# A change to a kernel

A Trainium2 kernel in Tile. Each change is traced through the code before it is run; then its result is given, and at the end why.

## The inputs

From the reference program:

~~~python
D_MODEL = 1024
BATCH = 1
SEQ = 2048
DEPTH = 1
CHUNK = 64
RET_HEADS = 4
RET_HEAD_DIM = D_MODEL // 8
RET_WIDTH = RET_HEADS * RET_HEAD_DIM
POOL_WINDOWS = (2, 4, 8, 16)
POOL_GROUPS = len(POOL_WINDOWS)
POOL_GROUP_DIM = D_MODEL // 8
POOL_WIDTH = POOL_GROUPS * POOL_GROUP_DIM
MIX_WIDTH = RET_WIDTH + POOL_WIDTH
IN_WIDTH = 4 * RET_WIDTH + POOL_WIDTH
D_FF = ((8 * D_MODEL // 3 + 127) // 128) * 128
CONV_WIDTH = 3
ROPE_BASE = 10000.0
LN_EPS = 1e-5
RMS_EPS = 1e-6
DEEPNORM_ALPHA = (2.0 * DEPTH) ** 0.25
DEEPNORM_BETA = (8.0 * DEPTH) ** -0.25
kernel_name = "hybrid_retention_pool_convffn_deepnorm"
_drawn_inputs = setup_inputs
def setup_inputs(seed: int = 0) -> dict:
    key = jax.random.key(seed)
    ks = jax.random.split(key, 20)
    f32 = jnp.float32
    L = DEPTH
    x = jax.random.normal(ks[0], (BATCH, SEQ, D_MODEL), f32)
    sd = D_MODEL ** -0.5
    w_qk = jax.random.normal(ks[1], (L, D_MODEL, 2 * RET_WIDTH), f32) * sd
    w_v = jax.random.normal(ks[2], (L, D_MODEL, RET_WIDTH), f32) * sd * DEEPNORM_BETA
    w_g = jax.random.normal(ks[3], (L, D_MODEL, RET_WIDTH), f32) * sd
    w_p = jax.random.normal(ks[4], (L, D_MODEL, POOL_WIDTH), f32) * sd * DEEPNORM_BETA
    w_in = jnp.concatenate([w_qk, w_v, w_g, w_p], axis=-1)
    w_pool = jax.random.normal(ks[5], (L, POOL_GROUPS, POOL_GROUP_DIM, POOL_GROUP_DIM), f32) * POOL_GROUP_DIM ** -0.5
    pool_scale = 1.0 + 0.1 * jax.random.normal(ks[6], (L, POOL_WIDTH), f32)
    w_out = jax.random.normal(ks[7], (L, MIX_WIDTH, D_MODEL), f32) * MIX_WIDTH ** -0.5 * DEEPNORM_BETA
    ln1_g = 1.0 + 0.05 * jax.random.normal(ks[8], (L, D_MODEL), f32)
    ln1_b = 0.02 * jax.random.normal(ks[9], (L, D_MODEL), f32)
    w_up = jax.random.normal(ks[10], (L, D_MODEL, 2 * D_FF), f32) * sd * DEEPNORM_BETA
    conv_w = jax.random.normal(ks[11], (L, CONV_WIDTH, D_FF), f32) * CONV_WIDTH ** -0.5
    conv_b = 0.02 * jax.random.normal(ks[12], (L, D_FF), f32)
    w_down = jax.random.normal(ks[13], (L, D_FF, D_MODEL), f32) * D_FF ** -0.5 * DEEPNORM_BETA
    ln2_g = 1.0 + 0.05 * jax.random.normal(ks[14], (L, D_MODEL), f32)
    ln2_b = 0.02 * jax.random.normal(ks[15], (L, D_MODEL), f32)
    return {"x": x, "w_in": w_in, "w_pool": w_pool, "pool_scale": pool_scale, "w_out": w_out,
            "ln1_g": ln1_g, "ln1_b": ln1_b, "w_up": w_up, "conv_w": conv_w, "conv_b": conv_b,
            "w_down": w_down, "ln2_g": ln2_g, "ln2_b": ln2_b}
def setup_inputs(seed=0):
    import zlib
    import numpy as np
    out = dict(_drawn_inputs(seed))
    spreads = {}
    factors = {'pool_scale': 3.073, 'ln1_b': 2.852, 'conv_b': 8.0, 'ln2_b': 2.869}
    for name, (base, spread) in spreads.items():
        noise = np.random.default_rng([zlib.crc32(name.encode()), seed]).standard_normal(out[name].shape)
        drawn = base * np.exp(spread * noise) if base else spread * noise
        out[name] = __import__('jax').numpy.asarray(drawn.astype(out[name].dtype))
    for name, factor in factors.items():
        out[name] = (out[name] * factor).astype(out[name].dtype)
    return out
~~~

## The kernel

This version passes the check below. Parts that the changes do not touch are left out, as marked.

~~~python
import math
from contextlib import ExitStack
import numpy as np
import concourse.bass as bass
import concourse.tile as tile
from concourse import mybir
from concourse._compat import with_exitstack
from concourse.masks import make_identity
F32 = mybir.dt.float32
F32R = mybir.dt.float32r
AF = mybir.ActivationFunctionType
ALU = mybir.AluOpType
AX = mybir.AxisListType
P = 128
S = 2048
DM = 1024
H = 4
DFF = 2816
NF = DFF // P
KD = DM // P
KH = KD // 2
TB = 512
NB = S // TB
SB = 2 * TB
NSB = S // SB
NS = TB // P
L = 128
WINDOWS = (2, 4, 8, 16)
HALO = 16
# ... lines 30 to 34 left out
OUT_ORDER = (4, 5, 0, 1, 6, 7, 2, 3)
POOL_TILES = (0, 2)
V, Q, K, PL, G = 0, 4, 8, 12, 16
IN_PAIRS = ((V, V + 1), (V + 2, V + 3)) + tuple(
    pair for h in range(H) for pair in ((Q + h, K + h), (PL + h, G + h)))
OPERANDS = ("a11", "s2", "s1", "a12", "s3", "a22", "s4")
PRODUCTS = {
    "p1": ("a11", "b11", "y", True), "p6": ("s2", "t2", "z", False), "p5": ("s1", "t1", "w", True),
    "p2": ("a12", "b21", "y", False), "p7": ("s3", "t3", "z", False),
    "p4": ("a22", "t4", "z", False), "p3": ("s4", "b22", "w", False),
# ... lines 45 to 50 stand in the diff
    dram = ctx.enter_context(tc.tile_pool(name="dram", bufs=1, space=bass.MemoryType.DRAM))
    proj = dram.tile([5 * H, P, S], F32, name="proj")
    mixT = dram.tile([2 * H, P, S], F32, name="mixT")
    y1 = dram.tile([S, DM], F32, name="y1")
    x1T = dram.tile([NSB, 2, 2, P, KH, TB], F32, name="x1T")
    sums_in = dram.tile([NSB, 4, P, KH, TB], F32, name="sums_in")
    sums_up = dram.tile([NSB, 4, P, KH, TB], F32, name="sums_up")
# ... lines 58 to 64 stand in the diff
    def psums(ph):
        return lambda name, bufs: ph.enter_context(
            tc.tile_pool(name=name, bufs=bufs, reuse_waits="tile", space=bass.MemoryType.PSUM))
    def split(hi, lo, src):
        nc.scalar.copy(hi, src)
        nc.vector.tensor_tensor(lo, src, hi.bitcast(F32), ALU.subtract)
    def mm3(ps, l_hi, l_lo, r_hi, r_lo, start, stop, **kw):
        nc.tensor.matmul(ps, l_hi, r_hi, start=start, stop=False, **kw)
        nc.tensor.matmul(ps, l_hi, r_lo, start=False, stop=False, **kw)
        nc.tensor.matmul(ps, l_lo, r_hi, start=False, stop=stop, **kw)
    const = ctx.enter_context(tc.tile_pool(name="const", bufs=1))
    ident = const.tile([P, P], F32, name="ident")
    make_identity(nc, ident)
    neg_half = const.tile([P, 4], F32, name="neg_half")
    nc.gpsimd.memset(neg_half, -0.5)
    warm = const.tile([P, 4], F32, name="warm")
    nc.scalar.activation(warm, neg_half, AF.Sigmoid)
# ... lines 82 to 100 stand in the diff
        def sums(self, x):
            add = nc.vector.tensor_tensor
            add(x["a22"], x["a21"], x["a22"], ALU.add)
            add(x["a21"], x["a11"], x["a21"], ALU.subtract)
            add(x["a11"], x["a22"], x["a11"], ALU.subtract)
            add(x["a12"], x["a12"], x["a11"], ALU.subtract)
            return {"s1": x["a22"], "s2": x["a11"], "s3": x["a21"], "s4": x["a12"]}
        def sums_to_dram(self, sb, j):
            x = {n: self.load_x(sb, n, j) for n in ("a21", "a22", "a11", "a12")}
            for name, a in self.sums(x).items():
# ... lines 111 to 117 stand in the diff
            for name in OPERANDS:
# ... lines 119 to 140 stand in the diff
                r["t3"] = r["b12"]
                sub(r["t3"], r["b22"], r["b12"])
            elif name == "t4":
# ... lines 144 to 150 stand in the diff
                return w
            if i not in self.raw:
                self.load_w(i)
            self.sum_of_w(self.raw[i], PRODUCTS[p][1])
            split(w[:, 0, :], w[:, 1, :], self.raw[i][PRODUCTS[p][1]])
            nc.gpsimd.dma_start(kept, w.bitcast(F32))
# ... lines 157 to 172 stand in the diff
                    made.append(self.prepare(*stream[len(made)]))
                op, _, c, opens = PRODUCTS[p]
                ps, w, x = self.bank(i, c), made[at], self.ops[i // self.n_pairs][op]
                for j in range(KH):
                    k = slice(j * P, (j + 1) * P)
                    mm3(ps, w[:, 0, k], w[:, 1, k], x[:, 0, j, :], x[:, 1, j, :],
# ... lines 179 to 185 stand in the diff
                self.finish(i, p, ps)
    def row_stat_rstd(dst, var, n):
        nc.gpsimd.tensor_tensor(dst, var, neg_half[:, :n], ALU.pow)
    def load_gb(pool, g, b):
        out = []
        for src in (g, b):
            r = pool.tile([P, DM], F32, name="gb", bufs=2)
# ... lines 193 to 195 left out
    def stats(st, y, n):
        nc.vector.bn_stats(st[:, n, :], y[:, n * 512:(n + 1) * 512])
    def layernorm(wk, st, y, gb, pieces=1):
        mv = wk.tile([P, 2], F32, name="mv", bufs=2)
        nc.vector.bn_aggr(mv, st.rearrange("p a b -> p (a b)"))
        nc.vector.tensor_scalar_add(mv[:, 1:2], mv[:, 1:2], LN_EPS)
        rs = wk.tile([P, 1], F32, name="rs", bufs=2)
        row_stat_rstd(rs, mv[:, 1:2], 1)
        nc.vector.scalar_tensor_tensor(y, y, mv[:, 0:1], gb[0], ALU.subtract, ALU.mult)
        for i in range(pieces):
            c = slice(i * DM // pieces, (i + 1) * DM // pieces)
            nc.vector.scalar_tensor_tensor(y[:, c], y[:, c], rs, gb[1][:, c], ALU.mult, ALU.add)
# ... lines 208 to 221 stand in the diff
            for n in range(len(units) + 2):
                if n < len(units):
                    self.steps += [(self.prep, units[n])]
                if n >= 2:
                    self.steps += [(self.gated, units[n - 2])]
# ... lines 227 to 233 stand in the diff
                nc.sync.dma_start(dst, t[src])
        def emit(self, count, ready):
            while count > 0 and self.steps and ready(*self.steps[0][1]):
                f, (b, h) = self.steps.pop(0)
# ... lines 238 to 244 stand in the diff
            return x.unsqueeze(1).broadcast_to([P, NS, P])
        def at(self, b):
            return slice(b * TB, (b + 1) * TB)
        def rope(self, b, i, name):
            x, z = self.tile(name), self.tile("z")
# ... lines 250 to 284 stand in the diff
                                    self.over_blocks(self.qdec[:, h, :]), ALU.mult)
        def states(self, b, h):
            r, n_kv = self.r[b, h], NS if b < NB - 1 else NS - 1
            ps = self.ps()
            for s in range(n_kv):
                nc.tensor.matmul(ps[:, cols(s)], r["kd"][:, cols(s)], r["v"][:, cols(s)],
                                 start=True, stop=True)
            old = self.tile("old")
# ... lines 293 to 300 left out
                    nc.vector.scalar_tensor_tensor(after[s], r["before"][s], GAMMA_L[h],
                                                   ps[:, cols(s)], ALU.mult, ALU.add)
        def outputs(self, b, h):
            r = self.r[b, h]
            ps_o = self.ps()
            for s in range(NS):
                first = b == 0 and s == 0
                nc.tensor.matmul(ps_o[:, cols(s)], r["sc"][:, cols(s)], r["v"][:, cols(s)],
                                 start=True, stop=first)
# ... lines 310 to 324 stand in the diff
            sg = self.tile("sg")
            nc.sync.dma_start(sg, proj[G + h, :, self.at(b)])
            ps = self.ps()
            for s in range(NS):
                nc.tensor.transpose(ps[:, cols(s)], r["rn"][:, cols(s)], ident)
            nc.vector.tensor_tensor(sg, ps, sg, ALU.mult)
            nc.gpsimd.dma_start(mixT[h, :, self.at(b)], sg)
        def pooled(self, b, g):
            w, n = WINDOWS[g], HALO + TB
            pt = self.lp.tile([P, n], F32, name="pt")
# ... lines 335 to 339 left out
            cur, half = pt, 1
            while half < w:
                nxt = self.lp.tile([P, n], F32, name="pw", bufs=2)
# ... lines 343 to 345 left out
                cur, half = nxt, 2 * half
            if b == 0:
                nc.vector.tensor_tensor(cur[:, HALO:2 * HALO], cur[:, HALO:2 * HALO],
                                        self.edge[:, g, :], ALU.mult)
            nc.vector.scalar_tensor_tensor(pt[:, HALO:], cur[:, HALO:], 1.0 / w, pt[:, HALO:],
                                           ALU.mult, ALU.subtract)
# ... lines 352 to 358 stand in the diff
                if plus is None:
                    nc.scalar.copy(o, ps)
                else:
                    nc.vector.tensor_tensor(o, plus, ps, ALU.add)
                sb, col = i // len(IN_PAIRS), IN_PAIRS[i % len(IN_PAIRS)][which]
                if col >= G:
                    sg = wk.tile([P, TB], F32, name="sgm")
                    nc.scalar.activation(sg, o, AF.Sigmoid)
                    nc.vector.tensor_tensor(o, o, sg, ALU.mult)
                c = sb * SB + half * TB
                nc.gpsimd.dma_start(proj[col, :, c:c + TB], o)
            def finish(i, p, ps):
                if p in ("p6", "p5"):
                    kept[p] = wk.tile([P, TB], F32, name="kept" + p)
                    nc.scalar.copy(kept[p], ps)
                elif p == "p2":
                    out(i, 0, 0, ps)
                elif p == "p7":
                    out(i, 1, 1, ps, kept["p5"])
                elif p == "p4":
# ... lines 379 to 393 stand in the diff
                    raw = lp.tile([P, HALO + TB], F32, name="pw", bufs=2)[:, :TB]
                    nc.sync.dma_start(raw, t["w_pool_t"])
                    scale = lp.tile([P, 4], F32, name="pscale")
# ... lines 397 to 412 stand in the diff
                nc.scalar.copy(o, ps)
                nc.gpsimd.dma_start(w_pool_out[m, i, :, j, :], o)
            def ready(b, h):
                return b < 2 or here[0] >= n + 5 + 2 * h
            here, due = [0], [0.0]
# ... lines 418 to 434 stand in the diff
            st.run(hook)
    def stage_mix(light):
# ... lines 437 to 459 stand in the diff
                for s in range(NS):
                    y = big.tile([P, DM], F32, name="y", bufs=5)
                    nc.sync.dma_start(y, t["x"][b * TB + s * P:b * TB + (s + 1) * P, :])
                    ys.append(y)
                    sts.append(wk.tile([P, 2, 6], F32, name="st", bufs=2 * NS))
# ... lines 465 to 471 stand in the diff
                        x1 = wk.tile([P, KH, P], F32, name="x1")
                        nc.scalar.copy(x1, pt.rearrange("p (k i) -> p k i", k=KH))
                        nc.gpsimd.dma_start(x1T[b // 2, b % 2, kh][:, :, tok], x1)
                    nc.scalar.mul(y, y, ALPHA)
# ... lines 476 to 482 stand in the diff
                    if j < KD - 1:
                        return
                    y, c = ys[s], slice(n * 512, (n + 1) * 512)
                    nc.vector.scalar_tensor_tensor(y[:, c], y[:, c], ALPHA, ps, ALU.mult, ALU.add)
                    stats(sts[s], y, n)
                    if n == 1:
                        layernorm(wk, sts[s], y, gb)
# ... lines 490 to 503 left out
            for b in range(NB):
                at = [0]
# ... lines 506 to 515 left out
                            load_mix(b + 1, k)
            while later:
                later.pop(0)()
    def stage_up():
# ... lines 520 to 526 stand in the diff
                    nc.scalar.copy(kept[p], ps)
                elif p == "p2":
                    kept[i, "v0"] = ps
                elif p == "p7":
                    g = kept[i, "g"] = wk.tile([P, 2 + SB], F32, name="g", bufs=2)
                    nc.gpsimd.tensor_copy(g[:, :2], g_halo[:, f, :])
                    nc.vector.tensor_tensor(g[:, 2 + TB:], kept["p5"], ps, ALU.add)
                elif p == "p4":
                    kept[i, "v1"] = ps
                elif p == "p3":
                    g = kept[i, "g"]
# ... lines 538 to 544 stand in the diff
                                                   ALU.add)
                    nc.vector.scalar_tensor_tensor(z, g[:, 0:SB], conv[:, f, 0:1], z, ALU.mult,
                                                   ALU.add)
                    sg = wk.tile([P, SB], F32, name="sg3")
                    nc.scalar.activation(sg, z, AF.Sigmoid)
# ... lines 550 to 559 stand in the diff
                    st.sums_to_dram(1, i - 4)
                if i == NF - 1 and p == "p1":
                    st.load_ops(1)
            for j in range(KH):
                st.sums_to_dram(0, j)
            st.load_ops(0)
            st.run(hook)
    def stage_down():
# ... lines 568 to 645 stand in the diff
    stage_down()
def _tables():
    f32 = np.float32
    inv = (f32(10000.0) ** (-np.arange(0, P, 2, dtype=f32) / f32(P))).astype(f32)
# ... lines 650 to 653 left out
    scale = P ** -0.5
# ... lines 655 to 658 left out
    kdec = np.stack([scale * np.exp(g * (L - 1.0 - i)) for g in lg], axis=1)
# ... lines 660 to 669 left out
def _layout(a):
    def quarters(left, right):
        both = np.stack([left, right]).reshape(2, 2, KH, P, P)
        return both.transpose(1, 0, 3, 2, 4).reshape(4, P, KH * P)
    def moving(w):
        return w.reshape(-1, 2, P, w.shape[1] // 512, 512).transpose(3, 0, 2, 1, 4)
# ... lines 676 to 678 left out
    up = a["w_up"][0].reshape(DM, 2 * NF, P)
    x = a["x"][0]
    conv = np.concatenate([a["conv_w"][0], a["conv_b"]], axis=0)
    return {
# ... lines 683 to 691 stand in the diff
        "ln1_g": a["ln1_g"][0], "ln1_b": a["ln1_b"][0],
        "ln2_g": a["ln2_g"][0], "ln2_b": a["ln2_b"][0],
    }
def kernel(**inputs):
# ... lines 696 to 711 left out
~~~

## The check

Each version is built for the chip and then run in the instruction-level simulator with its race detector on. The run must end, and the outputs must be finite and agree with the reference within bounds. A version can fail by a data race, a semaphore race, a deadlock, NaN or inf, wrong values, a read of memory that it has not written, or a refusal by the build. The simulator fills memory that was never written with NaN and refuses most reads of bytes that still belong to an earlier tile. Tile gives a tile its slot at its first write; tiles of one tag take their slots in the order in which the code first writes them, while other ready work may be reordered; a deadlock over slots is found when the kernel is built. The race detector takes semaphore waits and drains, with what follows from them, as order. Queue order serves between TensorE's matmuls and transposes, except in the row-tile case below; on another engine it does not order a compute instruction's write after an earlier compute instruction's read, whatever the distance. It also counts as data races, when nothing orders them, two engines on one PSUM bank and 32-partition quadrant, reads included; two matmuls from different row tiles of one tiling mode into one bank and quadrant; and two Pool instructions in which different Q7 cores both read or both write the same 16 partitions, the cores being counted from each operand's start partition. A wait on an engine's compute instruction covers its earlier compute instructions. Most reads of SBUF or PSUM bytes last written under another tensor's name are refused, padding included.

## Change 1, to the kernel above

~~~diff
--- before.py
+++ after.py
@@ -45,6 +45,8 @@
 }
 NAMES = tuple(PRODUCTS)
 LOOK = 4
+FH = NF // 2
+UP_ORDER = tuple(f for j in range(FH) for f in (j, j + FH))
 @with_exitstack
 def hybrid_block(ctx: ExitStack, tc: tile.TileContext, t: dict):
     nc = tc.nc
@@ -58,7 +60,8 @@
     cut_in = dram.tile([len(IN_PAIRS), 7, P, 2, KH * P], F32, name="cut_in")
     cut_up = dram.tile([NF, 7, P, 2, KH * P], F32, name="cut_up")
     w_pool_out = dram.tile([2, KD // 2, P, 2, 512], F32, name="w_pool_out")
-    uT = dram.tile([NF, P, S], F32, name="uT")
+    u_ops = dram.tile([7, NSB, FH, P, TB], F32, name="u_ops")
+    w_sums = dram.tile([2, FH, P, TB], F32, name="w_sums")
     def pools(ph):
         return lambda name, bufs=1, **kw: ph.enter_context(
             tc.tile_pool(name=name, bufs=bufs, reuse_waits="tile", **kw))
@@ -82,19 +85,41 @@
     g_halo = const.tile([P, NF, 2], F32, name="g_halo")
     nc.gpsimd.memset(g_halo, 0.0)
     conv = const.tile([P, NF, 4], F32, name="conv")
+    psy = ctx.enter_context(tc.tile_pool(name="psy", bufs=2, space=bass.MemoryType.PSUM))
+    psx = [ctx.enter_context(tc.tile_pool(name=n, bufs=1, space=bass.MemoryType.PSUM))
+           for n in ("psz0", "psz1", "psw")]
+    aux = ctx.enter_context(tc.tile_pool(name="aux", bufs=3, space=bass.MemoryType.PSUM))
+    ps_pools = {"y": (psy, psy), "z": psx[:2], "w": (psx[2], psx[2])}
+    def rotating(options):
+        at = [0]
+        def new():
+            at[0] += 1
+            return options[(at[0] - 1) % len(options)]()
+        return new
+    def bank_of(pool, name):
+        return lambda: pool.tile([P, TB], F32, name=name)
+    y_bank, aux_bank = bank_of(psy, "psy"), bank_of(aux, "pl")
+    main_bank = rotating([y_bank, bank_of(psx[0], "psz"), y_bank, bank_of(psx[1], "psz"),
+                          bank_of(psx[2], "psw")])
+    eight_banks = rotating([y_bank, bank_of(psx[0], "psz"), y_bank, bank_of(psx[1], "psz"),
+                            bank_of(psx[2], "psw"), aux_bank, aux_bank, aux_bank])
+    ring = ctx.enter_context(tc.tile_pool(name="ring", bufs=6))
+    tmp = ctx.enter_context(tc.tile_pool(name="tmp", bufs=1))
+    def new_w():
+        return ring.tile([P, 2, KH * P], F32R, name="w")
+    def temporary(name):
+        return lambda: tmp.tile([P, TB], F32, name=name)
+    new_x = rotating([temporary(n) for n in ("xq", "xk", "z", "qd", "vt")])
+    new_raw = rotating([temporary(n) for n in ("v", "kd", "sc", "sg", "old", "sq", "rn")])
     class Seven:
-        def __init__(self, ph, src, sum_of, n_pairs, w_src, cut, finish, new_x, new_w):
+        def __init__(self, ph, src, sum_of, n_pairs, w_src, cut, finish, plain=None):
             self.src, self.sum_of, self.n_pairs, self.w_src = src, sum_of, n_pairs, w_src
-            self.cut, self.finish, self.new_x, self.new_w = cut, finish, new_x, new_w
-            pool, psum = pools(ph), psums(ph)
-            self.op_pool = pool("op")
-            self.w_pool = pool("wp", 6)
-            y, w = psum("psy", 2), psum("psw", 1)
-            self.ps = {"y": (y, y), "w": (w, w), "z": (psum("psz0", 1), psum("psz1", 1))}
+            self.cut, self.finish, self.plain = cut, finish, plain
+            self.op_pool = pools(ph)("op")
             self.ops = [{} for _ in range(NSB)]
             self.raw, self.banks = {}, {}
         def load_x(self, sb, name, j):
-            x = self.new_x()
+            x = new_x()
             nc.sync.dma_start(x, self.src[sb, int(name[1]) - 1, int(name[2]) - 1, :, j, :]
                               if name[0] == "a" else self.sum_of[sb, int(name[1]) - 1, :, j, :])
             return x
@@ -111,7 +136,8 @@
                 nc.gpsimd.dma_start(self.sum_of[sb, int(name[1]) - 1, :, j, :], a)
         def split_op(self, sb, name, j, x):
             if name not in self.ops[sb]:
-                self.ops[sb][name] = self.op_pool.tile([P, 2, KH, TB], F32R, name="op", bufs=7)
+                slot = "s4" if name == "a21" else name
+                self.ops[sb][name] = self.op_pool.tile([P, 2, KH, TB], F32R, name="op" + slot)
             o = self.ops[sb][name]
             split(o[:, 0, j, :], o[:, 1, j, :], x)
         def load_ops(self, sb):
@@ -119,22 +145,23 @@
                 for j in range(KH):
                     self.split_op(sb, name, j, self.load_x(sb, name, j))
         def first_ops(self, sb):
+            for name in ("a11", "a12", "a21", "a22"):
+                for j in range(KH):
+                    self.split_op(sb, name, j, self.load_x(sb, name, j))
             for j in range(KH):
-                x = {n: self.load_x(sb, n, j) for n in ("a11", "a21", "a22", "a12")}
-                for name in ("a11", "a22", "a12"):
-                    self.split_op(sb, name, j, x[name])
+                x = {n: self.load_x(sb, n, j) for n in ("a21", "a22", "a11", "a12")}
                 for name, a in self.sums(x).items():
                     self.split_op(sb, name, j, a)
-        def load_w(self, i):
-            r = {}
+        def load_w(self, i, new=new_raw):
+            r = {"new": new}
             for n, name in enumerate(("b11", "b12", "b21", "b22")):
-                r[name] = self.new_w()
+                r[name] = r["new"]()
                 nc.sync.dma_start(r[name], self.w_src[i, n])
             self.raw[i] = r
         def sum_of_w(self, r, name):
             sub = lambda out, a, b: nc.vector.tensor_tensor(out, a, b, ALU.subtract)
             if name == "t2":
-                r["t1"], r["t2"] = r["b11"], self.new_w()
+                r["t1"], r["t2"] = r["b11"], r["new"]()
                 sub(r["t1"], r["b12"], r["b11"])
                 sub(r["t2"], r["b22"], r["t1"])
             elif name == "t3":
@@ -144,7 +171,10 @@
                 r["t4"] = r["t2"]
                 sub(r["t4"], r["b21"], r["t2"])
         def prepare(self, i, p):
-            w = self.w_pool.tile([P, 2, KH * P], F32R, name="w")
+            w = new_w()
+            if i < 0:
+                split(w[:, 0, :], w[:, 1, :], self.raw[0][p])
+                return w
             kept = self.cut[i % self.n_pairs, NAMES.index(p)]
             if i >= self.n_pairs:
                 nc.sync.dma_start(w.bitcast(F32), kept)
@@ -157,16 +187,36 @@
             return w
         def bank(self, i, c):
             if (i, c) not in self.banks:
-                self.banks[i, c] = self.ps[c][i % 2].tile([P, TB], F32, name="ps" + c)
+                self.banks[i, c] = ps_pools[c][i % 2].tile([P, TB], F32, name="ps" + c)
             return self.banks[i, c]
+        def first_pair(self):
+            self.load_w(0)
+            w, x = {}, self.ops[0]
+            for n, (c, half, parts) in enumerate((
+                    ("y", 0, ("a11", "b11", "a12", "b21")), ("w", 0, ("a11", "b12", "a12", "b22")),
+                    ("y", 1, ("a21", "b11", "a22", "b21")), ("z", 1, ("a21", "b12", "a22", "b22")))):
+                ps = ps_pools[c][0].tile([P, TB], F32, name="ps" + c)
+                for m in range(2):
+                    op, name = parts[2 * m:2 * m + 2]
+                    if name not in w:
+                        w[name] = self.prepare(-1, name)
+                    for j in range(KH):
+                        k = slice(j * P, (j + 1) * P)
+                        mm3(ps, w[name][:, 0, k], w[name][:, 1, k], x[op][:, 0, j, :],
+                            x[op][:, 1, j, :], m == 0 and j == 0, m == 1 and j == KH - 1,
+                            skip_group_check=True)
+                self.plain(n % 2, half, ps)
         def run(self, hook):
             n = self.n_pairs * NSB
             stream = []
-            for i in range(n + 1):
+            first = 0 if self.plain is None else 1
+            for i in range(first, n + 1):
                 stream += [(i, "p1")] * (i < n)
-                stream += [(i - 1, "p4"), (i - 1, "p3")] * (i > 0)
+                stream += [(i - 1, "p4"), (i - 1, "p3")] * (i > first)
                 stream += [(i, "p6"), (i, "p5"), (i, "p2"), (i, "p7")] * (i < n)
             made = []
+            if first:
+                self.first_pair()
             for at, (i, p) in enumerate(stream):
                 hook(i, p)
                 while len(made) < min(at + 1 + LOOK, len(stream)):
@@ -179,7 +229,7 @@
                         opens and j == 0, j == KH - 1, skip_group_check=True)
                 if p == "p1":
                     z = self.bank(i, "z")
-                    if i < 2:
+                    if i < 3:
                         nc.tensor.matmul(z, w[:, 0, 0:P], x[:, 0, 0, :], start=True, stop=True,
                                          skip_group_check=True)
                     nc.scalar.copy(z, ps)
@@ -208,14 +258,14 @@
     def cols(s):
         return slice(s * P, (s + 1) * P)
     class Light:
-        def __init__(self, lp, ps):
-            self.lp, self.ps = lp, ps
+        def __init__(self, lp):
+            self.lp, self.ps = lp, aux_bank
             self.state = lp.tile([P, H, P], F32, name="state")
             self.dmask = lp.tile([P, H, P], F32, name="dmask")
             self.qdec = lp.tile([P, H, P], F32, name="qdec")
             self.kdec = lp.tile([P, H], F32, name="kdec")
             self.edge = lp.tile([P, 4, HALO], F32, name="edge")
-            self.r, self.cs = {}, {}
+            self.r, self.cs = {}, (None, None)
             units = [(b, h) for b in range(2) for h in range(H)]
             units += [(b, h) for h in range(H) for b in range(2, NB)]
             self.steps = []
@@ -227,7 +277,8 @@
                 if 1 <= n <= len(units):
                     self.steps += [(self.outputs, units[n - 1])]
                 if n < len(units):
-                    self.steps += [(f, units[n]) for f in (self.scores, self.pooled, self.states)]
+                    self.steps += [(f, units[n]) for f in (self.turned_v, self.turned_k, self.scores,
+                                                           self.pooled, self.states)]
         def constants(self):
             for dst, src in ((self.dmask, "dmask"), (self.qdec, "qdec"), (self.kdec, "kdec"),
                              (self.edge, "edge"), (conv, "conv")):
@@ -238,7 +289,7 @@
                 f(b, h)
                 count -= 1
         def tile(self, name):
-            return self.lp.tile([P, TB], F32, name=name)
+            return tmp.tile([P, TB], F32, name=name)
         def blk(self, x):
             return x.rearrange("p (s i) -> p s i", s=NS)
         def over_blocks(self, x):
@@ -250,35 +301,38 @@
             nc.sync.dma_start(x, proj[i, :, self.at(b)])
             nc.sync.dma_start(z[0:64, :], proj[i, 64:128, self.at(b)])
             nc.sync.dma_start(z[64:128, :], proj[i, 0:64, self.at(b)])
-            nc.vector.tensor_tensor(x, x, self.cs[b][:, 0, :], ALU.mult)
-            nc.vector.tensor_tensor(z, z, self.cs[b][:, 1, :], ALU.mult)
+            nc.vector.tensor_tensor(x, x, self.cs[1][:, 0, :], ALU.mult)
+            nc.vector.tensor_tensor(z, z, self.cs[1][:, 1, :], ALU.mult)
             nc.vector.tensor_tensor(x, x, z, ALU.add)
             return x
         def prep(self, b, h):
-            if b not in self.cs:
-                cs = self.cs[b] = self.lp.tile([P, 2, TB], F32, name="cs", bufs=2)
-                nc.sync.dma_start(cs, t["cos_sin"][:, :, self.at(b)])
-                if b == NB - 1:
-                    self.cs.pop(b - 2, None)
+            if self.cs[0] != b:
+                self.cs = b, self.lp.tile([P, 2, TB], F32, name="cs")
+                nc.sync.dma_start(self.cs[1], t["cos_sin"][:, :, self.at(b)])
             r = self.r[b, h] = {}
             vt = r["vt"] = self.tile("vt")
             nc.sync.dma_start(vt, proj[V + h, :, self.at(b)])
             r["k"] = self.rope(b, K + h, "xk")
             r["q"] = self.rope(b, Q + h, "xq")
+        def turned_v(self, b, h):
+            r, ps = self.r[b, h], self.ps()
+            for s in range(NS):
+                nc.tensor.transpose(ps[:, cols(s)], r["vt"][:, cols(s)], ident)
+            r["v"] = self.tile("v")
+            nc.scalar.copy(r["v"], ps)
+        def turned_k(self, b, h):
+            r, ps = self.r[b, h], self.ps()
+            for s in range(NS):
+                nc.tensor.transpose(ps[:, cols(s)], r["k"][:, cols(s)], ident)
+            r["kd"] = self.tile("kd")
+            nc.scalar.activation(r["kd"], ps, AF.Copy, scale=self.kdec[:, h:h + 1])
         def scores(self, b, h):
-            r = self.r[b, h]
-            ps_v, ps_k, ps_s = self.ps(), self.ps(), self.ps()
+            r, ps = self.r[b, h], self.ps()
             for s in range(NS):
-                nc.tensor.transpose(ps_v[:, cols(s)], r["vt"][:, cols(s)], ident)
-            for s in range(NS):
-                nc.tensor.transpose(ps_k[:, cols(s)], r["k"][:, cols(s)], ident)
-            for s in range(NS):
-                nc.tensor.matmul(ps_s[:, cols(s)], r["k"][:, cols(s)], r["q"][:, cols(s)],
+                nc.tensor.matmul(ps[:, cols(s)], r["k"][:, cols(s)], r["q"][:, cols(s)],
                                  start=True, stop=True)
-            r["v"], r["kd"], r["sc"] = self.tile("v"), self.tile("kd"), self.tile("sc")
-            nc.scalar.copy(r["v"], ps_v)
-            nc.scalar.activation(r["kd"], ps_k, AF.Copy, scale=self.kdec[:, h:h + 1])
-            nc.vector.tensor_tensor(self.blk(r["sc"]), self.blk(ps_s),
+            r["sc"] = self.tile("sc")
+            nc.vector.tensor_tensor(self.blk(r["sc"]), self.blk(ps),
                                     self.over_blocks(self.dmask[:, h, :]), ALU.mult)
             q_d = r["qd"] = self.tile("qd")
             nc.vector.tensor_tensor(self.blk(q_d), self.blk(r["q"]),
@@ -310,15 +364,16 @@
                 if not first:
                     nc.tensor.matmul(ps_o[:, cols(s)], r["qd"][:, cols(s)], r["before"][s],
                                      start=False, stop=True)
+            rn = r["rn"] = self.tile("rn")
+            nc.scalar.copy(rn, ps_o)
             sq = self.tile("sq")
-            nc.scalar.activation(sq, ps_o, AF.Square)
+            nc.scalar.activation(sq, rn, AF.Square)
             ss = self.lp.tile([P, NS], F32, name="ss", bufs=2)
             nc.vector.tensor_reduce(ss, self.blk(sq), AX.X, ALU.add)
             nc.vector.tensor_scalar(ss, ss, 1.0 / P, RMS_EPS, ALU.mult, ALU.add)
             rstd = self.lp.tile([P, NS], F32, name="rstd", bufs=2)
             row_stat_rstd(rstd, ss, NS)
-            r["rn"] = self.tile("rn")
-            nc.vector.tensor_tensor(self.blk(r["rn"]), self.blk(ps_o),
+            nc.vector.tensor_tensor(self.blk(rn), self.blk(rn),
                                     rstd.unsqueeze(2).broadcast_to([P, NS, P]), ALU.mult)
         def gated(self, b, h):
             r = self.r.pop((b, h))
@@ -352,7 +407,6 @@
             nc.gpsimd.dma_start(mixT[H + g, :, self.at(b)], pt[:, HALO:])
     def stage_in(lp, light):
         with ExitStack() as ph:
-            wk = pools(ph)("wk1")
             kept = {}
             def out(i, which, half, ps, plus=None):
                 o = wk.tile([P, TB], F32, name="o", bufs=4)
@@ -379,15 +433,9 @@
                     out(i, 0, 1, ps)
                 elif p == "p3":
                     out(i, 1, 0, ps, kept["p6"])
-            def rotating(names):
-                at = [0]
-                def new():
-                    at[0] += 1
-                    return lp.tile([P, TB], F32, name=names[at[0] % len(names)])
-                return new
             st = Seven(ph, t["xT"], sums_in, len(IN_PAIRS), t["w_in"], cut_in, finish,
-                       rotating(("xq", "xk", "z", "qd", "vt")),
-                       rotating(("v", "kd", "sc", "sg", "old", "sq", "rn")))
+                       lambda which, half, ps: out(0, which, half, ps))
+            wk = pools(ph)("wk1")
             n = len(IN_PAIRS)
             def fold(k):
                 if k < 0:
@@ -397,16 +445,16 @@
                     nc.sync.dma_start(scale, t["pool_scale"])
                     for g in range(4):
                         nc.vector.tensor_scalar_mul(raw[:, cols(g)], raw[:, cols(g)], scale[:, g:g + 1])
-                    wpool = kept["wpool"] = lp.tile([P, 2, 4 * P], F32R, name="wpool")
+                    wpool = kept["wpool"] = wk.tile([P, 2, 4 * P], F32R, name="wpool")
                     split(wpool[:, 0, :], wpool[:, 1, :], raw)
                     return
                 (m, j), i = divmod(k // 2, 2), POOL_TILES[k % 2]
                 g, wpool = OUT_ORDER[2 * i + j] - H, kept["wpool"]
                 raw = lp.tile([P, HALO + TB], F32, name="pw", bufs=2)[:, :TB]
                 nc.sync.dma_start(raw, t["w_out"][m, i, :, j, :])
-                w = st.w_pool.tile([P, 2, KH * P], F32R, name="w")
+                w = new_w()
                 split(w[:, 0, :], w[:, 1, :], raw)
-                ps = light.ps()
+                ps = aux_bank()
                 mm3(ps, wpool[:, 0, cols(g)], wpool[:, 1, cols(g)], w[:, 0, :], w[:, 1, :],
                     True, True)
                 o = wk.tile([P, TB], F32, name="o", bufs=4)
@@ -418,17 +466,21 @@
             def hook(i, p):
                 if p != "p4" and p != "p3":
                     here[0] = i + (p != "p1")
-                if i == 1 and p == "p1":
+                if i == 2 and p == "p1":
                     light.constants()
                 if p == "p5" and 2 <= i < 6:
                     st.sums_to_dram(1, i - 2)
+                if i == 6 and p == "p1":
+                    st.load_w(0, new_x)
+                    for name in NAMES:
+                        st.prepare(0, name)
                 if p == "p2" and 4 <= i < 9:
                     for k in ((-1,), (0, 1), (2, 3), (4, 5), (6, 7))[i - 4]:
                         fold(k)
                 if i == n - 1 and p == "p1":
                     st.load_ops(1)
                 if i > n or i == n and p not in ("p1", "p6"):
-                    due[0] += 1.3
+                    due[0] += 1.45
                     light.emit(int(due[0]), ready)
                     due[0] -= int(due[0])
             st.first_ops(0)
@@ -437,23 +489,24 @@
         with ExitStack() as ph:
             pool = pools(ph)
             big, wk = pool("big2"), pool("wk2", 2)
-            mm = psums(ph)("mm2", 5)
-            def ps_mm():
-                return mm.tile([P, 512], F32, name="ps")
             wo = {}
             for n in range(2):
                 for i in range(KD // 2):
                     w = wo[n, i] = big.tile([P, 2, 1024], F32R, name="wo", bufs=8)
-                    raw = wk.tile([P, 1024], F32, name="raw2")
                     src = w_pool_out if i in POOL_TILES else t["w_out"]
-                    nc.sync.dma_start(raw, src[n, i].rearrange("p a b -> p (a b)"))
-                    split(w[:, 0, :], w[:, 1, :], raw)
+                    for j in range(2):
+                        raw = wk.tile([P, 512], F32, name="raw2")
+                        nc.sync.dma_start(raw, src[n, i, :, j, :])
+                        split(w[:, 0, j * 512:(j + 1) * 512], w[:, 1, j * 512:(j + 1) * 512], raw)
             gb = load_gb(big, "ln1_g", "ln1_b")
             later, mix = [], {}
             def load_mix(b, k):
-                raw = wk.tile([P, TB], F32, name="mr", bufs=3)
+                raw = wk.tile([P, TB], F32, name="mr")
                 nc.sync.dma_start(raw, mixT[k, :, b * TB:(b + 1) * TB])
-                m = mix[b, k] = big.tile([P, 2, TB], F32R, name="u", bufs=11)
+                if OUT_ORDER.index(k) < 3:
+                    m = mix[b, k] = new_w()
+                else:
+                    m = mix[b, k] = big.tile([P, 2, TB], F32R, name="u", bufs=7)
                 split(m[:, 0, :], m[:, 1, :], raw)
             def contract(b, between):
                 ys, sts, pss = [], [], {}
@@ -465,7 +518,7 @@
                 def turn(s):
                     y, tok = ys[s], cols(s)
                     for kh in range(2):
-                        pt = ps_mm()
+                        pt = aux_bank()
                         for j in range(KH):
                             k = kh * KH + j
                             nc.tensor.transpose(pt[:, cols(j)], y[:, cols(k)], ident)
@@ -476,7 +529,7 @@
                     nc.gpsimd.dma_start(y1[b * TB + s * P:b * TB + (s + 1) * P, :], y)
                 def step(n, j, s):
                     if j == 0:
-                        pss[n, s] = ps_mm()
+                        pss[n, s] = main_bank()
                     c, tok = slice((j % 2) * 512, (j % 2 + 1) * 512), cols(s)
                     a, w, ps = mix[b, OUT_ORDER[j]], wo[n, j // 2], pss[n, s]
                     mm3(ps, a[:, 0, tok], a[:, 1, tok], w[:, 0, c], w[:, 1, c], j == 0, j == KD - 1)
@@ -520,7 +573,7 @@
         with ExitStack() as ph:
             kept = {}
             def finish(i, p, ps):
-                sb, f = divmod(i, NF)
+                sb, f = i // NF, UP_ORDER[i % NF]
                 h0, h1 = slice(0, TB), slice(TB, SB)
                 if p in ("p6", "p5"):
                     kept[p] = wk.tile([P, TB], F32, name="kept" + p)
@@ -538,7 +591,7 @@
                     nc.vector.tensor_tensor(g[:, 2:2 + TB], kept["p6"], ps, ALU.add)
                     if sb < NSB - 1:
                         nc.gpsimd.tensor_copy(g_halo[:, f, :], g[:, SB:])
-                    z = wk.tile([P, SB], F32, name="zz", bufs=2)
+                    z = wk.tile([P, SB], F32, name="zz", bufs=4)
                     nc.scalar.activation(z, g[:, 2:], AF.Identity, bias=conv[:, f, 3:4],
                                          scale=conv[:, f, 2:3])
                     nc.vector.scalar_tensor_tensor(z, g[:, 1:1 + SB], conv[:, f, 1:2], z, ALU.mult,
@@ -550,10 +603,28 @@
                     nc.vector.tensor_tensor(z[:, h0], z[:, h0], kept[i, "v0"], ALU.mult)
                     nc.vector.tensor_tensor(z[:, h1], z[:, h1], kept[i, "v1"], ALU.mult)
                     nc.vector.tensor_tensor(z, z, sg, ALU.mult)
-                    nc.gpsimd.dma_start(uT[f, :, sb * SB:(sb + 1) * SB], z)
-            st = Seven(ph, x1T, sums_up, NF, t["w_up"], cut_up, finish,
-                       lambda: wk.tile([P, TB], F32, name="xr", bufs=5),
-                       lambda: wk.tile([P, TB], F32, name="raw", bufs=7))
+                    to_down(sb, f, z)
+            def to_down(sb, f, z):
+                h0, h1, j = slice(0, TB), slice(TB, SB), f % FH
+                def keep(name, a):
+                    nc.gpsimd.dma_start(u_ops[OPERANDS.index(name), sb, j], a)
+                def add(name, a, b, op):
+                    r = wk.tile([P, TB], F32, name="us", bufs=4)
+                    nc.vector.tensor_tensor(r, a, b, op)
+                    keep(name, r)
+                    return r
+                if f < FH:
+                    kept["left"] = z
+                    keep("a11", z[:, h0])
+                    return
+                left = kept["left"]
+                keep("a12", z[:, h0])
+                keep("a22", z[:, h1])
+                add("s3", left[:, h0], left[:, h1], ALU.subtract)
+                s1 = add("s1", left[:, h1], z[:, h1], ALU.add)
+                s2 = add("s2", s1, left[:, h0], ALU.subtract)
+                add("s4", z[:, h0], s2, ALU.subtract)
+            st = Seven(ph, x1T, sums_up, NF, t["w_up"], cut_up, finish)
             wk = pools(ph)("wk3")
             def hook(i, p):
                 if p == "p5" and 4 <= i < 8:
@@ -568,78 +639,120 @@
         with ExitStack() as ph:
             pool = pools(ph)
             big, wk = pool("big4"), pool("wk4", 2)
-            dn = psums(ph)("dn4", 8)
-            order, made, at = [], [], [0]
-            for b in range(NB):
-                order += [(n, i) for n in range(2) for i in range(NF // 2)]
-            def weight():
-                i = at[0]
-                at[0] += 1
-                while len(made) < min(i + 3, len(order)):
-                    raw = big.tile([P, 1024], F32, name="raw4", bufs=3)
-                    w = big.tile([P, 2, 1024], F32R, name="wd", bufs=6)
-                    n, k = order[len(made)]
-                    nc.sync.dma_start(raw, t["w_down"][n, k].rearrange("p a b -> p (a b)"))
-                    split(w[:, 0, :], w[:, 1, :], raw)
-                    made.append(w)
-                return made[i]
-            us = {}
-            def load_u(b, f):
-                if (b, f) in us or b == NB:
-                    return
-                raw = wk.tile([P, TB], F32, name="ur", bufs=4)
-                nc.sync.dma_start(raw, uT[f, :, b * TB:(b + 1) * TB])
-                u = us[b, f] = big.tile([P, 2, TB], F32R, name="u4", bufs=25)
+            order = ("p1", "p6", "p5", "p2", "p7", "p4", "p3")
+            ws, us, ys, sts, part = {}, {}, {}, {}, {}
+            def load_w(name, f):
+                raw = new_raw()
+                if name in ("t1", "t2"):
+                    nc.sync.dma_start(raw, w_sums[int(name[1]) - 1, f])
+                else:
+                    nc.sync.dma_start(raw, t["w_down"]["b11 b12 b21 b22".split().index(name), f])
+                return raw
+            def make_w(p, f):
+                name = PRODUCTS[p][1]
+                sub = lambda out, a, b: nc.vector.tensor_tensor(out, a, b, ALU.subtract)
+                if name[0] == "b" or name == "t1":
+                    raw = load_w(name, f)
+                elif name == "t2":
+                    raw, b12, t1 = (load_w(n, f) for n in ("b22", "b12", "b11"))
+                    sub(t1, b12, t1)
+                    sub(raw, raw, t1)
+                    nc.gpsimd.dma_start(w_sums[0, f], t1)
+                    nc.gpsimd.dma_start(w_sums[1, f], raw)
+                else:
+                    raw, less = (load_w(n, f) for n in
+                                 (("b22", "b12") if name == "t3" else ("b21", "t2")))
+                    sub(raw, raw, less)
+                w = ws[p, f] = big.tile([P, 2, 512], F32R, name="wd", bufs=16)
+                split(w[:, 0, :], w[:, 1, :], raw)
+            def make_u(p, sb, f):
+                raw = new_x()
+                nc.sync.dma_start(raw, u_ops[OPERANDS.index(PRODUCTS[p][0]), sb, f])
+                u = us[p, sb, f] = new_w()
                 split(u[:, 0, :], u[:, 1, :], raw)
+            def add(out, a, b):
+                nc.vector.tensor_tensor(out, a, b, ALU.add)
+            def tokens(sb, half, s):
+                return sb * SB + half * TB + s * P
+            def rows(sb, s):
+                for half in range(2):
+                    y = ys[sb, s, half] = big.tile([P, DM], F32, name="y4", bufs=4 * NS)
+                    r0 = tokens(sb, half, s)
+                    nc.sync.dma_start(y, y1[r0:r0 + P, :])
+                    sts[sb, s, half] = wk.tile([P, 2, 6], F32, name="st4", bufs=4 * NS)
+                part[sb, s] = big.tile([P, TB], F32, name="part", bufs=2 * NS)
+            def normed(sb, s, half, last):
+                y, st, r0 = ys[sb, s, half], sts[sb, s, half], tokens(sb, half, s)
+                out = t["out"][r0:r0 + P, :]
+                layernorm(wk, st, y, gb, 2 if last else 1)
+                if last:
+                    for q, h in ((nc.sync, slice(0, 512)), (nc.scalar, slice(512, DM))):
+                        q.dma_start(out[:, h], y[:, h])
+                else:
+                    nc.gpsimd.dma_start(out, y)
+            def done(p, sb, s, ps):
+                c1, c2 = slice(0, 512), slice(512, DM)
+                if p == "p1":
+                    rows(sb, s)
+                y, z, u = ys[sb, s, 0], ys[sb, s, 1], part[sb, s]
+                if p == "p1":
+                    nc.scalar.copy(u, ps)
+                    add(y[:, c1], y[:, c1], ps)
+                elif p == "p6":
+                    add(u, u, ps)
+                elif p == "p5":
+                    add(y[:, c2], y[:, c2], ps)
+                    add(z[:, c2], z[:, c2], ps)
+                    add(y[:, c2], y[:, c2], u)
+                elif p == "p2":
+                    add(y[:, c1], y[:, c1], ps)
+                    stats(sts[sb, s, 0], y, 0)
+                elif p == "p7":
+                    add(u, u, ps)
+                    add(z[:, c2], z[:, c2], u)
+                    add(z[:, c1], z[:, c1], u)
+                    stats(sts[sb, s, 1], z, 1)
+                elif p == "p4":
+                    add(z[:, c1], z[:, c1], ps)
+                    stats(sts[sb, s, 1], z, 0)
+                    normed(sb, s, 1, False)
+                elif p == "p3":
+                    add(y[:, c2], y[:, c2], ps)
+                    stats(sts[sb, s, 0], y, 1)
+                    normed(sb, s, 0, sb == NSB - 1)
+            stream = [(p, sb, f) for p in order for sb in range(NSB) for f in range(FH)]
+            u_made, w_made, pss = [0], [0], {}
+            def ahead(at):
+                while u_made[0] < min(at + 4, len(stream)):
+                    make_u(*stream[u_made[0]])
+                    u_made[0] += 1
+                p, sb, f = stream[at]
+                need = order.index(p) * FH + (f + 4 if sb == 0 else FH + f + 4)
+                while w_made[0] < min(need, order.index(p) * FH + FH + f + 4 if sb else
+                                      order.index(p) * FH + FH, 7 * FH):
+                    make_w(order[w_made[0] // FH], w_made[0] % FH)
+                    w_made[0] += 1
+            def step(p, sb, f, s):
+                if f == 0:
+                    pss[s] = eight_banks()
+                w, u = ws[p, f], us[p, sb, f]
+                mm3(pss[s], u[:, 0, cols(s)], u[:, 1, cols(s)], w[:, 0, :], w[:, 1, :],
+                    f == 0, f == FH - 1)
+                if f == FH - 1:
+                    done(p, sb, s, pss[s])
             gb = load_gb(big, "ln2_g", "ln2_b")
-            for b in range(NB):
-                last = b == NB - 1
-                ys, sts, pss, ws = [], [], {}, {}
+            tail = 5
+            for at, (p, sb, f) in enumerate(stream[:-tail]):
+                ahead(at)
                 for s in range(NS):
-                    ys.append(big.tile([P, DM], F32, name="y4", bufs=5))
-                    sts.append(wk.tile([P, 2, 6], F32, name="st4", bufs=2 * NS))
-                def step(n, j, s):
-                    if j == 0:
-                        pss[n, s] = dn.tile([P, 512], F32, name="pd")
-                    if (n, j // 2) not in ws:
-                        ws[n, j // 2] = weight()
-                    c, tok = slice((j % 2) * 512, (j % 2 + 1) * 512), cols(s)
-                    a, w, ps = us[b, j], ws[n, j // 2], pss[n, s]
-                    mm3(ps, a[:, 0, tok], a[:, 1, tok], w[:, 0, c], w[:, 1, c], j == 0, j == NF - 1)
-                    if j < NF - 1:
-                        return
-                    y, c, r0 = ys[s], slice(n * 512, (n + 1) * 512), b * TB + s * P
-                    if n == 0:
-                        nc.sync.dma_start(y, y1[r0:r0 + P, :])
-                    nc.vector.tensor_tensor(y[:, c], y[:, c], ps, ALU.add)
-                    stats(sts[s], y, n)
-                    if n == 1:
-                        out = t["out"][r0:r0 + P, :]
-                        if not last:
-                            layernorm(wk, sts[s], y, gb)
-                            nc.gpsimd.dma_start(out, y)
-                        else:
-                            layernorm(wk, sts[s], y, gb, 2)
-                            for q, h in ((nc.sync, slice(0, 512)), (nc.scalar, slice(512, DM))):
-                                q.dma_start(out[:, h], y[:, h])
-                cut = NF if not last else 12
-                for j in range(NF):
-                    load_u(b, j)
-                    load_u(b, min(j + 1, NF - 1))
-                    for s in range(NS):
-                        step(0, j, s)
-                for j in range(cut):
-                    for s in range(NS):
-                        step(1, j, s)
-                    if not last and j >= NF - 3:
-                        load_u(b + 1, j - NF + 3)
-                for s in range(NS):
-                    for j in range(cut, NF):
-                        step(1, j, s)
+                    step(p, sb, f, s)
+            ahead(len(stream) - 1)
+            for s in range(NS):
+                for p, sb, f in stream[-tail:]:
+                    step(p, sb, f, s)
     with ExitStack() as ph:
         lp = pools(ph)("light")
-        lps = psums(ph)("lps", 3)
-        light = Light(lp, lambda: lps.tile([P, 512], F32, name="pl"))
+        light = Light(lp)
         stage_in(lp, light)
         stage_mix(light)
     stage_up()
@@ -683,9 +796,10 @@
         "xT": x.reshape(NSB, 2, TB, 2, KH, P).transpose(0, 1, 3, 5, 4, 2),
         "x": x,
         "w_in": np.stack([quarters(tiles[:, i], tiles[:, j]) for i, j in IN_PAIRS]),
-        "w_up": np.stack([quarters(up[:, f], up[:, NF + f]) for f in range(NF)]),
+        "w_up": np.stack([quarters(up[:, f], up[:, NF + f]) for f in UP_ORDER]),
         "w_out": moving(a["w_out"][0].reshape(KD, P, DM)[list(OUT_ORDER)].reshape(DM, DM)),
-        "w_down": moving(a["w_down"][0]),
+        "w_down": a["w_down"][0].reshape(2, FH, P, 2, 512).transpose(0, 3, 1, 2, 4).reshape(
+            4, FH, P, 512),
         "w_pool_t": a["w_pool"][0].transpose(2, 0, 1),
         "pool_scale": a["pool_scale"][0].reshape(4, P).T,
         "conv": conv.reshape(4, NF, P).transpose(2, 1, 0),
~~~

### Trace

1. Hunks in order.
 - `FH = 11` and `UP_ORDER` (0, 11, 1, 12, ...) are new.
 - DRAM: `uT` goes; `u_ops [7,2,11,128,512]` and `w_sums [2,11,128,512]` come.
 - Kernel-wide PSUM pools: `psy` 2, `psz0`, `psz1` and `psw` 1 each, `aux` 3. Kernel-wide SBUF: `ring` (6) and `tmp` (12 names).
 - `Seven`: operand tags become `"op" + slot`, with `a21` sharing `ops4`; `load_w` takes `new`; `first_pair` is added; the stream starts at pair 1; the seed test becomes `i < 3`.
 - `Light`: temporaries move to `tmp`, one `cs`, `scores` is split in three, `rn` is copied out of PSUM.
 - `stage_in`: pair 0's cut weights are made at `i == 6`; emission rate is 1.45.
 - `stage_mix`: banks come from `main_bank`/`aux_bank`, three mix tiles from `ring`.
 - `stage_up`: writes `u_ops`. `stage_down` becomes a seven-product scheme. The layouts of `w_up` and `w_down` change.

2. PSUM space. 2+1+1+1+3 = 8 banks. `bank` names its tiles `"ps" + c`, and `bank_of` uses "psy", "psz", "psw", so each pool keeps one tag and the count stays 8.

3. SBUF space, in bytes per partition. `ring` is 6×4096 and `tmp` 12×2048: 49152. Const is about 1120.
 - Down: `wd` 16×4096 = 65536, `y4` 16×4096 = 65536, `part` 16384, `gb` 8192, `st4` 16×64 = 1024, small 128. Total 207072.
 - Up: seven operands ×16384 = 114688, kept 4096, `g` about 8256, `zz` 16384, `sg3` 4096, `us` 8192. Total about 205984.
 - The Trainium skill's SBUF page gives about 208 KiB usable, 212992. Both fit. The in stage sums to about 200 KB and the mix stage to about 203 KB from printed tiles; a few light lines are left out.

4. Does `ops4` deadlock? `first_ops` writes `a21`, then at j=0 the first `s4` piece, same tag, one slot. `s4` must wait for the release of `a21`, whose last readers are the matmuls of `first_pair`, later in the code. Those need `a11`, `a12`, `a21`, `a22`, all split in the first loop, and raws from `new_raw` (v, kd, sc, sg), which `new_x` does not touch.
 The blocked `s4` j=0 holds `qd`. The rotation gives j=1 vt, xq, xk, z, and j=2's `a21` wants `qd`, so it waits too. Nothing in `first_pair` uses those tags. Its four `ring` tiles come first in that tag, and its banks are two `psy`, `psw`, `psz0`. Ready work may be reordered past the blocked write, so the matmuls run, `a21` is released and `s4` follows. No cycle.

5. Values of `first_pair`. n=0: a11·b11 + a12·b21 goes to `plain(0, 0)`; n=1: b12/b22 to `(1, 0)`; n=2: a21/a22 with b11/b21 to `(0, 1)`; n=3 to `(1, 1)`. These match `out` of p2, p3, p4 and p7. `start` is on m=0, j=0 only, `stop` on m=1, j=3.

6. Written bits of the z banks. z is seeded by `nc.scalar.copy(z, ps)` and then accumulated with no start. The PSUM page says ScalarE does not change the bits and a matmul without the first flag adds only where they are set. With first=1, pairs 1 and 2 cover `psz1` and `psz0`; with first=0, pairs 0 and 1 do. The dummy matmul spans 512 columns. Later z tiles find all bits set. In `stage_up` the dummies set them again after the mix stage.

7. Stream and raw tags. First trip: (1,p1), then p6, p5, p2, p7; the next trip has (2,p1),(1,p4),(1,p3). The last is (n-1,p4),(n-1,p3). Each pair takes 5 of 7 raw tags. `load_w(i+1)` takes offsets 5, 6, 0, 1 of pair i: 0 and 1 are b11/t1 and b12/t3, last read at p5 and p7, earlier in the stream. t2(i+1) takes offset 2, b21(i), last read at p4(i), also earlier. Closed.

8. Who writes `cut_in[0]`? `i >= self.n_pairs` reads it at i=10. The hook at (6,p1) runs `st.load_w(0, new_x)` and `prepare(0, name)` for all seven names, ending in `nc.gpsimd.dma_start(kept, ...)`. Four tags hold b's and the fifth t2, in product order. Four prepared weights are live in `ring` then and two slots free; the seven new ones are released by their store, not by a matmul. Closed.

9. `load_ops(1)` at (9,p1): each tag's old operand is released in product order p1, p6, p5, p2, p7, p4, p3, and `OPERANDS` lists them in that order. The `new_x` chain waits in step with it; weights use other tags. No cycle.

10. `Light` with one slot per name: `outputs(n-1)` precedes `turned_v(n)`, so v, kd, sc and qd are read before their next writers in code. `gated(n-2)` precedes `outputs(n-1)`, so `rn` is free. `cs` reloads whenever b changes. `turned_v`, `turned_k` and `scores` each take one of three `aux` banks and evacuate it.
 Steps total 16×8 = 128. About 68 hooks ×1.45 is 98, so roughly 30 remain for the mix stage. Readiness already held h=3, b≥2 back (n+11 = 21 against a maximum of 20), so that stage must drain a remainder anyway; its draining lines are left out and no verdict rests on them.

11. Mix slots: three of each block's eight tiles take `ring` (3+3 = 6), five take `u` (5+2). A later load waits only for matmuls of block b. `pss` needs four live banks of five.

12. `stage_up`: pair order is left, right. `kept["left"]` is z of f<11, read one pair later; `zz` has four slots. s1 = left[h1]+z[h1], s2 = s1−left[h0], s3 = left[h0]−left[h1], s4 = z[h0]−s2. All seven `u_ops` planes get written for j=0..10. `w_up` is stacked in `UP_ORDER`, while conv and halo use f.

13. `stage_down` algebra. t4 here is b21−t2, so p4 is added. y[c1]=P1+P2. u=P1+P6; y[c2]=P5+u+P3. After p7 u=P1+P6+P7; z[c2]=P5+u; z[c1]=u+P4. All four agree with the product. Each half's `stats` follows its final addition. `w_sums` is written at p6 and read at p5 and p4, later in the code. The `w_down` reshape gives b11, b12, b21, b22 in that order.

14. `stage_down` slots. At sb=1, `ahead` makes weights to f+15 of the product while f.. are live: 15 of 16. At f=10 that is 25, three into the second next set after the first 11; the next product's sb=0 asks for less. Each u lookahead holds 4 of 6; the tail holds 5. `y4` and `st4` are allocated 16 times, `part` 8, never reused. Eight banks serve two alternating groups of four. t2 takes three distinct raw tags. Each `add` has at most one PSUM input, as the PSUM page requires of VectorE.

15. Weighing: no fault emerged. The riskiest new access is the first write of `s4` into the slot of `a21`; the independence of `first_pair`, with `new_raw` and `ring` apart from `new_x`, closes it. Remaining risk lies in the left-out mix lines and the tight SBUF. The forecast is that the version passes.

Verdict before the run: it passes the check (chance of passing: 83 in 100).

### Result

The version passed the check. It also gave the right result on a Trainium2 chip.

## Why change 1 passed

A near version deadlocked:

~~~text
DeadlockException: Deadlock detected!
Tile pt_2365 (needed by I-2366, InstMemset from kernel.py::391) is waiting for a slot of tag 'pt' (without tag= or offset=, a tile's tag is its name) of pool 'light' (bufs=1); all of that tag's slots are held by pt_2204.
Tile cs_2770 (needed by I-2771, InstDMACopy from kernel.py::311) is waiting for a slot of tag 'cs' (without tag= or offset=, a tile's tag is its name) of pool 'light' (bufs=1); all of that tag's slots are held by cs_2110.
[cut]
~~~

From that version to this one:

~~~diff
--- before.py
+++ after.py
@@ -153,8 +153,8 @@
                 for name, a in self.sums(x).items():
                     self.split_op(sb, name, j, a)
-        def load_w(self, i):
-            r = {}
+        def load_w(self, i, new=new_raw):
+            r = {"new": new}
             for n, name in enumerate(("b11", "b12", "b21", "b22")):
-                r[name] = new_raw()
+                r[name] = r["new"]()
                 nc.sync.dma_start(r[name], self.w_src[i, n])
             self.raw[i] = r
@@ -162,5 +162,5 @@
             sub = lambda out, a, b: nc.vector.tensor_tensor(out, a, b, ALU.subtract)
             if name == "t2":
-                r["t1"], r["t2"] = r["b11"], new_raw()
+                r["t1"], r["t2"] = r["b11"], r["new"]()
                 sub(r["t1"], r["b12"], r["b11"])
                 sub(r["t2"], r["b22"], r["t1"])
@@ -471,6 +471,6 @@
                 if p == "p5" and 2 <= i < 6:
                     st.sums_to_dram(1, i - 2)
-                if i == 3 and p == "p1":
-                    st.load_w(0)
+                if i == 6 and p == "p1":
+                    st.load_w(0, new_x)
                     for name in NAMES:
                         st.prepare(0, name)
~~~

The version most easily breaks where pair 0's cut weights are made in the middle of the stream. At the hook for (6,p1), `LOOK = 4` has already prepared (6,p1), (5,p4), (5,p3) and (6,p6). Pair 6 therefore still holds raw tiles that (6,p5) and later products will read. `st.load_w(0, new_x)` puts pair 0's five tiles on the five `new_x` tags. Their earlier tiles end in stores of `sums_to_dram`, last called at i = 5, which need no `ring` slot. The seven `new_w()` tiles then pass through `ring`, each released by its split and store.

The near version called `st.load_w(0)` at i = 3 on `new_raw`. Seven tags, five per pair: pair 0's b21, b22 and t2 fall on pair 3's b11/t1, b12/t3 and b21. Those are released only by the splits of (3,p5), (3,p7) and (3,p2) and, for b21, also by the subtraction of (3,p4). Those splits write `ring` tiles that come after pair 0's seven in tag order, while pair 0's p6 tile waits for t2. That is a cycle. The message confirms the deadlock but, as printed, shows only `pt` and `cs` waiting, likely downstream; the raw and `ring` pair is not named. The rule on slots and tag order is the one stated with the check.

The trace in hindsight. Step 8 decided it: `new_x` tags, two free `ring` slots, release by store. It did not set pair 0's tiles against pair 6's unread raws; the near version's fault is that clash with pair 3's raws; step 15 named `a21`/`s4` instead.

Step 4 is false in "The blocked `s4` j=0 holds `qd`". Sixteen loads precede it, so j=0 takes xk, z, qd, vt, and `s4`, made in a12, holds `vt`. j=1 takes xq, xk, z, qd, and j=2's a21 wants `vt`. The closure stands, since `first_pair` uses none of these tags.

The pass settles the tight SBUF and `a21`/`s4`. Steps 3 and 10 touched left-out lines.

To carry over. When a change inserts an extra weight load into a software-pipelined stream, count the rotating tags from the lookahead point: a new tile must not take the slot of one whose remaining reader writes a later tile of a ring that the new work fills first.
